# A change to a kernel

A Trainium2 kernel in raw Bass. Each change is traced through the code before it is run; then its result is given, and at the end why.

## The inputs

From the reference program:

~~~python
D_MODEL = 1024
BATCH = 1
SEQ = 1024
DEPTH = 1
DEC_BATCH = 1
DEC_SEQ = 64
PAST_LEN = 512
CHUNK = 64
Q_BLOCK = 128
D_LRU = 1024
N_LRU_HEADS = 8
LRU_HEAD = D_LRU // N_LRU_HEADS
CONV_W = 4
LRU_C = 8.0
N_HEADS = 8
N_KV_HEADS = 2
HEAD_DIM = 128
GROUP = N_HEADS // N_KV_HEADS
D_ATT = N_HEADS * HEAD_DIM
KV_DIM = N_KV_HEADS * HEAD_DIM
N_IDX_HEADS = 8
IDX_DIM = 64
TOPK_MAX = 256
D_MIX = D_LRU + D_ATT
IN_SPLITS = (D_LRU, D_LRU, D_ATT, KV_DIM, KV_DIM, D_ATT, N_IDX_HEADS * IDX_DIM, IDX_DIM, N_IDX_HEADS)
IN_OFFSETS = (1024, 2048, 3072, 3328, 3584, 4608, 5120, 5184)
D_IN = 5192
EPS = 1e-6
kernel_name = "hybrid_rglru_dsa_stream_step"
_drawn_inputs = setup_inputs
def setup_inputs(seed: int = 0) -> dict:
    key = jax.random.key(seed)
    ks = jax.random.split(key, 24)
    f32 = jnp.float32
    nrm = lambda k, s, sc: jax.random.normal(k, s, f32) * sc
    u = jax.random.uniform(ks[20], (DEPTH, D_LRU), f32, 0.9, 0.999)
    p = u ** (1.0 / LRU_C)
    lru_lambda = jnp.log(p) - jnp.log1p(-p)
    return {
        "x_prompt": nrm(ks[0], (BATCH, SEQ, D_MODEL), 1.0),
        "x_sample": nrm(ks[1], (DEC_BATCH, DEC_SEQ, D_MODEL), 1.0),
        "c_prompt": nrm(ks[2], (BATCH, D_MODEL), 1.0),
        "c_sample": nrm(ks[3], (DEC_BATCH, D_MODEL), 1.0),
        "cache_k": nrm(ks[4], (DEPTH, DEC_BATCH, PAST_LEN, N_KV_HEADS, HEAD_DIM), 1.0),
        "cache_v": nrm(ks[5], (DEPTH, DEC_BATCH, PAST_LEN, N_KV_HEADS, HEAD_DIM), 1.0),
        "cache_idx_k": nrm(ks[6], (DEPTH, DEC_BATCH, PAST_LEN, IDX_DIM), 1.0),
        "state_lru_h": nrm(ks[7], (DEPTH, DEC_BATCH, D_LRU), 0.5),
        "state_conv": nrm(ks[8], (DEPTH, DEC_BATCH, CONV_W - 1, D_LRU), 1.0),
        "w_mod": nrm(ks[9], (DEPTH, D_MODEL, 3 * D_MODEL), 0.5 * D_MODEL ** -0.5),
        "b_mod": nrm(ks[10], (DEPTH, 3 * D_MODEL), 0.02),
        "g_norm": 1.0 + nrm(ks[11], (DEPTH, D_MODEL), 0.02),
        "w_in": nrm(ks[12], (DEPTH, D_MODEL, D_IN), D_MODEL ** -0.5),
        "conv_w": nrm(ks[13], (DEPTH, CONV_W, D_LRU), CONV_W ** -0.5),
        "conv_b": nrm(ks[14], (DEPTH, D_LRU), 0.02),
        "w_r": nrm(ks[15], (DEPTH, N_LRU_HEADS, LRU_HEAD, LRU_HEAD), LRU_HEAD ** -0.5),
        "b_r": nrm(ks[16], (DEPTH, N_LRU_HEADS, LRU_HEAD), 0.02),
        "w_i": nrm(ks[17], (DEPTH, N_LRU_HEADS, LRU_HEAD, LRU_HEAD), LRU_HEAD ** -0.5),
        "b_i": nrm(ks[18], (DEPTH, N_LRU_HEADS, LRU_HEAD), 0.02),
        "lru_lambda": lru_lambda,
        "g_a": 1.0 + nrm(ks[19], (DEPTH, D_LRU), 0.02),
        "g_b": 1.0 + nrm(ks[21], (DEPTH, D_ATT), 0.02),
        "w_out": nrm(ks[22], (DEPTH, D_MIX, D_MODEL), D_MIX ** -0.5),
        "g_final": 1.0 + nrm(ks[23], (D_MODEL,), 0.02),
    }
def setup_inputs(seed=0):
    import zlib
    import numpy as np
    out = dict(_drawn_inputs(seed))
    spreads = {}
    factors = {'g_norm': 2.771, 'b_r': 8.0, 'b_i': 7.042, 'g_a': 8.0, 'g_b': 8.0, 'g_final': 2.902}
    for name, (base, spread) in spreads.items():
        noise = np.random.default_rng([zlib.crc32(name.encode()), seed]).standard_normal(out[name].shape)
        drawn = base * np.exp(spread * noise) if base else spread * noise
        out[name] = __import__('jax').numpy.asarray(drawn.astype(out[name].dtype))
    for name, factor in factors.items():
        out[name] = (out[name] * factor).astype(out[name].dtype)
    return out
~~~

## The kernel

This version passes the check below. Parts that the changes do not touch are left out, as marked.

~~~python
import concourse.bass as bass
import concourse.mybir as mybir
import numpy as np
from concourse.alu_op_type import AluOpType as ALU
F32 = mybir.dt.float32
F32R = mybir.dt.float32r
BF16 = mybir.dt.bfloat16
ACT = mybir.ActivationFunctionType
P = 128
D = 1024
KT = D // P
T_PROMPT = 1024
T_SAMPLE = 64
S0 = T_PROMPT + 4
TP = S0 + T_SAMPLE
NCH = 3
CH = TP // NCH
# ... lines 18 to 29 left out
NT = 9
ROUND_ONE_TILES = (7, 6, 5, 4, 3, 2)
XA, ZA, QQ, KK, VV, ZB, IQ, IK = 0, 1024, 2048, 3072, 3328, 3584, 4608, 5120
V_SHIFT, V_SCALE, V_GATE, V_GN, V_CW, V_CB, V_LAM, V_BR, V_BI, V_GA, V_GB, V_H0, V_SC, V_DECAY, NVEC = (
    0, 8, 16, 24, 32, 64, 72, 80, 88, 96, 104, 112, 120, 144, 160)
J_IQ, J_Q, J_K, J_V, J_LRU, J_ZB, J_END = 1, 5, 13, 15, 17, 33, 41
S_LRU, S_ZB = 17, 49
SETS_PER_STEP = 4
def tile_at(i):
    return (i * P, P) if i < NT - 1 else (S0, T_SAMPLE)
# ... lines 40 to 125 left out
TURN_BANK_USERS = [step for step in attention_order() if step[0] in ("turn", "row")]
def turn_bank(kind, n):
    return 4 + TURN_BANK_USERS.index((kind, n)) % 2
# ... lines 129 to 142 stand in the diff
LAST_ROUNDS = 3
FIRST_TILES = (7, 6)
FIRST_ROUNDS = (7, 7, 7, 6, 6, 6)
# ... lines 146 to 150 left out
def build(nc, a):
    def sem(name):
        return nc.alloc_semaphore(name)
    base = (nc.sbuf_base + 31) // 32 * 32
    def at(name, shape, dt, off):
        return nc.alloc_sbuf_tensor_at(name, shape, dt, offset=off)
    def nbytes(shape, dt):
        n = 2 if dt == BF16 else 4
        for s in shape[1:]:
            n *= s
        return (n + 31) // 32 * 32
    class Zone:
        def __init__(self, start):
            self.start = self.end = start
        def take(self, name, shape, dt):
            t = at(name, shape, dt, self.end)
            self.end += nbytes(shape, dt)
            assert self.end <= nc.sbuf_usable_end, (name, self.end)
            return t
    keep = Zone(base)
    ident = keep.take("ident", [P, P], F32)
    ones = keep.take("ones", [P, P], F32)
    vec = keep.take("vec", [P, NVEC], F32)
    mod = keep.take("mod", [P, 16, 2], F32)
    shiftscale = keep.take("shiftscale", [P, KT, 2], F32)
    gate_cols = keep.take("gate_cols", [P, KT, 2], F32)
    silc = keep.take("silc", [P, KT, 2], F32)
# ... lines 178 to 180 left out
    soft = keep.take("soft", [P, 4, KT], F32)
# ... lines 182 to 185 left out
    rstd = keep.take("rstd", [P, 3, NT], F32)
# ... lines 187 to 189 left out
    held = soft[:, 0, 0:1]
    lasts = keep.take("lasts", [P, 8, 8], F32)
    lasts_t = keep.take("lasts_t", [64, P], F32)
    hsq = keep.take("hsq", [P, TP], F32)
    zone_scores = keep.end
    scores = keep.take("scores", [P, SCORES], F32)
    zone_h = keep.end
    zh = Zone(zone_h)
# ... lines 198 to 207 stand in the diff
    zone_wsplit = zw.end
    w_hi = zw.take("w_hi", [P, 2, KT, P], F32R)
    w_lo = zw.take("w_lo", [P, 2, KT, P], F32R)
    zone_s = zw.end
    zs = Zone(zone_s)
    stage = zs.take("stage", [P, 2, TP], F32)
    zone_x = zs.end
    z = Zone(zone_x)
    x_in = z.take("x_in", [P, NT, D], F32)
    x_t = z.take("x_t", [P, KT, TP], F32)
    vrows = z.take("vrows", [P, 2, P], F32)
    z = Zone(zone_x)
    iq_parts = z.take("iq_parts", [P, NH, TP], F32R)
# ... lines 221 to 227 left out
    padded = z.take("padded", [P, TP + 4], F32)
    conv = z.take("conv", [P, TP], F32)
    conv_hi = z.take("conv_hi", [P, TP], F32R)
    conv_lo = z.take("conv_lo", [P, TP], F32R)
    gate_r = z.take("gate_r", [P, TP], F32)
    gate_i = z.take("gate_i", [P, TP], F32)
    decay_t = z.take("decay_t", [P, TP], F32)
    tanh_t = z.take("tanh_t", [P, TP], F32)
    mult = z.take("mult", [P, TP], F32)
    hidden = z.take("hidden", [P, TP], F32)
    silu_z = z.take("silu_z", [P, TP], F32)
    y_a = z.take("y_a", [P, TP], F32)
# ... lines 240 to 268 left out
    probs_a = z.take("probs_a", [P, 4, D], F32)
    o_norm = z.take("o_norm", [P, 512], F32)
    probs_c = at("probs_c", [P, 8, 2 * P], F32, zone_scores)
    probs_b = at("probs_b", [P, 4, D], F32, zone_wsplit)
    z = Zone(zone_h)
    woa_hi = z.take("woa_hi", [P, KT, D], F32R)
    woa_lo = z.take("woa_lo", [P, KT, D], F32R)
    zone_pt = z.end
    pt_hi = z.take("pt_hi", [P, 2, 512], F32R)
    wo_raw = at("wo_raw", [P, 2, D], F32, zone_w)
    z = Zone(zone_x)
    wob_hi = z.take("wob_hi", [P, KT, D], F32R)
    wob_raw = at("wob_raw", [P, KT, D], F32, z.end)
    wob_lo = z.take("wob_lo", [P, KT, D], F32R)
    gf_rows = z.take("gf_rows", [P, D], F32)
    z = Zone(zone_bias + nbytes([P, bias_at(2)], BF16))
    acc = [z.take("acc0", [P, D], F32), z.take("acc1", [P, D], F32), at("acc2", [P, D], F32, zone_pt)]
    x_res = at("x_res", [P, 2, D], F32, zone_w)
    y_fin = at("y_fin", [P, 2, D], F32, zone_s)
# ... lines 288 to 291 left out
    gate_rows = z.take("gate_rows", [P, 2, D], F32)
    y_raw = z.take("y_raw", [P, 2, KT, P], F32)
    ps = nc.alloc_psum_tensor("ps", [P, 8, 512], F32)
    q_s = nc.dram_tensor("q_scratch", [NH, P, TP], F32, kind="Internal").ap()
    k_s = nc.dram_tensor("k_scratch", [NKV, P, TP], F32, kind="Internal").ap()
    zb_s = nc.dram_tensor("zb_scratch", [NH, P, TP], F32, kind="Internal").ap()
    y_s = nc.dram_tensor("y_scratch", [2, KT, P, TP], F32, kind="Internal").ap()
    w_in = a["w_in"].rearrange("l (k p) n -> p (l k) n", p=P)
    w_mod = a["w_mod"].rearrange("l (p k) n -> p (l k) n", k=KT)
    w_out = a["w_out"].rearrange("l (k p) n -> (l k) p n", p=P)
    def f32(ap):
        return ap.bitcast(F32)
    def row_slice(ap, i):
        p, s = ap
        return p[i * P:(i + 1) * P] if i < NT - 1 else s
    x_rows = (a["x_prompt"].rearrange("b t d -> (b t) d"), a["x_sample"].rearrange("b t d -> (b t) d"))
    y_rows = (a["y_prompt"].rearrange("b t d -> (b t) d"), a["y_sample"].rearrange("b t d -> (b t) d"))
# ... lines 309 to 315 stand in the diff
    set_ready = sem("set_ready")
    set_read = sem("set_read")
    const_done = sem("const_done")
    const_zero = sem("const_zero")
    vec_t = sem("vec_t")
    vec_done = sem("vec_done")
    init_done = sem("init_done")
    silc_done = sem("silc_done")
# ... lines 324 to 332 stand in the diff
    mod_ready = sem("mod_ready")
    mod_step = sem("mod_step")
    h_full = sem("h_full")
    h_hi_done = sem("h_hi_done")
    h_lo_done = sem("h_lo_done")
    h_lo_pool = sem("h_lo_pool")
    soft_act = sem("soft_act")
# ... lines 340 to 440 left out
    with block:
        @block.sync
        def _(sp):
            def load_w(j, col, width=P):
                if not isinstance(j, int) or j >= 2:
                    sp.wait_ge(w_lo_done, j - 1)
                slot = load_w.slot
                load_w.slot = 1 - slot
                sp.dma_start(w_raw[:, slot, :, 0:width], w_in[:, :, bass.ds(col, width)]).then_inc(w_landed[slot], 16)
            load_w.slot = 0
            def rows(r0, n, ap, tile=0):
# ... lines 452 to 462 stand in the diff
            rows(V_CB, 8, a["conv_b"].rearrange("l (r c) -> (l r) c", c=P))
            rows(V_LAM, 8, a["lru_lambda"].rearrange("l (r c) -> (l r) c", c=P))
# ... lines 465 to 468 left out
            rows(V_H0, 8, a["state_lru_h"].rearrange("l b (r c) -> (l b r) c", c=P))
            rows(0, 24, a["state_conv"].rearrange("l b j (r c) -> (l b j r) c", c=P), 1)
# ... lines 471 to 484 stand in the diff
                        "l b (s p) d -> p (l b s) d", p=P)).then_inc(cik_in, 16)
            sp.wait_ge(ik_read, 2)
# ... lines 487 to 490 left out
            load_w(J_Q, QQ)
            load_w(J_Q + 1, QQ + P)
# ... lines 493 to 495 left out
            with sp.Fori(0, 4) as i:
                for u in range(2):
                    load_w(i * 2 + (J_Q + 2 + u), i * (2 * P) + (QQ + P * (2 + u)))
# ... lines 499 to 504 left out
            for m in range(4):
                j = J_K + m
                if m < 2:
                    load_w(j + 2, KK + P * (m + 2))
                    sp.wait_ge(set_read, 3 * j + 3)
                    sp.dma_start(k_s[m], stage[:, j % 2, :]).then_inc(staged[j % 2], 16)
                else:
                    load_w(j + 2, XA if m == 2 else ZA)
# ... lines 513 to 526 left out
            def load_gate_block(i):
                if not isinstance(i, int) or i > 0:
                    sp.wait_ge(gate_ready, i)
                sp.dma_start(wg_raw[:, :, :], w_mod[:, :, bass.ds(i * P + 2 * D, P)]).then_inc(wg_in, 16)
# ... lines 531 to 552 left out
            def load_keys():
                sp.wait_ge(v_lo_done, 2)
                for g in range(NKV):
                    sp.dma_start(k_raw[:, g, 0:T_PROMPT], k_s[g, :, 0:T_PROMPT]).then_inc(k_in, 16)
                    sp.dma_start(k_raw[:, g, T_PROMPT + PAST:], k_s[g, :, S0:]).then_inc(k_in, 16)
# ... lines 558 to 671 left out
            sp.dma_start(gf_rows[:, :], a["g_final"].rearrange("(b d) -> b d", b=1).broadcast_to([P, D])).then_inc(gf_in, 16)
# ... lines 673 to 692 left out
        def _(pool):
            pool.memset(ident[:, :], 0.0).then_inc(const_zero, 1)
            pool.wait_ge(const_zero, 1)
            pool.affine_select(out=ident[:, :], in_=ident[:, :], compare_op=ALU.not_equal, fill=1.0, base=0,
                               pattern=[[-1, P]], channel_multiplier=1).then_inc(const_done, 1)
            pool.memset(ones[:, :], 1.0).then_inc(const_done, 1)
            pool.memset(x_t[:, :, T_PROMPT:S0], 0.0).then_inc(const_done, 1)
            pool.memset(hsq[:, :], 0.0).then_inc(hsq_step, 1)
            def split_w(j, slot, width=P):
                pool.wait_ge(w_hi_done, j + 1)
                pool.tensor_tensor(w_lo[:, slot, :, 0:width], w_raw[:, slot, :, 0:width],
                                   f32(w_hi[:, slot, :, 0:width]), ALU.subtract).then_inc(w_lo_done, 1)
            split_w(0, 0, 72)
            split_w(1, 1)
            for k in POOL_LOW:
                pool.wait_ge(h_hi_done, k + 1)
                pool.tensor_tensor(h_lo[:, k, :], x_t[:, k, :], f32(h_hi[:, k, :]), ALU.subtract).then_inc(h_lo_pool, 1)
# ... lines 710 to 712 left out
            for u, (i, h, p_) in enumerate(INDEX_UNITS):
# ... lines 714 to 726 left out
                else:
                    pool.tensor_tensor(r, r, weights, ALU.mult).then_inc(pool_added, 1)
                    pool.wait_ge(pool_added, 2 * v + 1)
                    pool.tensor_tensor(out, out, r, ALU.add).then_inc(pool_added, 1)
# ... lines 731 to 736 left out
            def split_gates(i):
                pool.wait_ge(gw_hi_done, i + 1)
                pool.tensor_tensor(gw_lo[:, :, :], gw_raw[:, :, :], f32(gw_hi[:, :, :]), ALU.subtract).then_inc(gw_lo_done, 1)
            def split_conv(i):
                pool.wait_ge(conv_hi_done, i + 1)
                pool.tensor_tensor(conv_lo[:, :], conv[:, :], f32(conv_hi[:, :]), ALU.subtract).then_inc(conv_lo_done, 1)
# ... lines 743 to 745 left out
            def square_hidden(i):
# ... lines 747 to 749 left out
                pool.tensor_tensor(hsq[:, :], hsq[:, :], mult[:, :], ALU.add).then_inc(hsq_step, 1)
# ... lines 751 to 763 left out
            def scale_zb(m):
                slot = (J_ZB + m) % 2
                pool.wait_ge(set_read, 3 * (S_ZB + m) + 3 if m else 3 * (S_ZB - 2) + 3)
                pool.tensor_tensor(stage[:, slot, :], stage[:, slot, :],
                                   vec[:, V_GB + m:V_GB + m + 1].broadcast_to([P, TP]), ALU.mult).then_inc(zb_scaled, 1)
            def split_q(p_):
# ... lines 770 to 773 left out
                pool.tensor_tensor(q_lo[:, heads, 0:rows_], q_raw[:, heads, 0:rows_], f32(q_hi[:, heads, 0:rows_]),
                                   ALU.subtract).then_inc(q_lo_done, 1)
# ... lines 776 to 779 left out
            for m in range(1, KT):
# ... lines 781 to 783 left out
                if m == 3:
                    pool.wait_ge(v_hi_done, 2)
                    pool.tensor_tensor(v_lo[:, 0:12, :], v_raw[:, 0:12, :], f32(v_hi[:, 0:12, :]),
                                       ALU.subtract).then_inc(v_lo_done, 1)
                    pool.tensor_tensor(v_lo[0:T_SAMPLE, 12, :], v_raw[0:T_SAMPLE, 12, :],
                                       f32(v_hi[0:T_SAMPLE, 12, :]), ALU.subtract).then_inc(v_lo_done, 1)
                if m == 5:
                    pool.wait_ge(k_hi_done, 1)
                    pool.tensor_tensor(k_lo[:, 0, :], k_raw[:, 0, :], f32(k_hi[:, 0, :]), ALU.subtract).then_inc(k_lo_done, 1)
                if m == 6:
                    split_q(0)
            def split_y(e):
                rows_ = tile_at(OUT_ORDER[e][0])[1]
                pool.wait_ge(y_hi_done, e + 1)
                pool.tensor_tensor(y_lo[:, e % 2, :, 0:rows_], y_raw[:, e % 2, :, 0:rows_],
                                   f32(y_hi[:, e % 2, :, 0:rows_]), ALU.subtract).then_inc(y_lo_done, 1)
            pool.wait_ge(ssa_ready, 1)
            pool.memset(hsq[:, :], 0.0).then_inc(osum, 1)
            for kind, n in attention_order():
                if kind == "head":
# ... lines 804 to 807 left out
                    if n % GROUP == GROUP - 1 and 0 <= k < KT:
                        pool.wait_ge(wo_hi_done, k + 1)
                        pool.tensor_tensor(woa_lo[:, k, :], wo_raw[:, k % 2, :], f32(woa_hi[:, k, :]),
                                           ALU.subtract).then_inc(wo_lo_done, 1)
                elif kind == "prep":
                    split_y(n)
                elif kind == "out":
                    t0, r = tile_at(PASSES[n][0])
                    pool.wait_ge(o_sq_done, n + 1)
                    pool.tensor_tensor(o_sq[:, 0:2 * r], o_sq[:, 0:2 * r], o_sq[:, 2 * r:4 * r], ALU.add).then_inc(osum, 1)
                    pool.wait_ge(osum, 3 * n + 2)
                    pool.tensor_tensor(o_sq[:, 0:r], o_sq[:, 0:r], o_sq[:, r:2 * r], ALU.add).then_inc(osum, 1)
                    pool.wait_ge(osum, 3 * n + 3)
                    pool.tensor_tensor(hsq[:, t0:t0 + r], hsq[:, t0:t0 + r], o_sq[:, 0:r], ALU.add).then_inc(osum, 1)
# ... lines 822 to 824 left out
        def _(act):
            act.wait_ge(c_in, 32)
            nc.scalar.activation(silc[:, :, :], craw[:, :, :].rearrange("p b k -> p k b"), ACT.Silu).then_inc(silc_done, 1)
            act.wait_ge(init_done, 1)
            def square_x(i):
# ... lines 830 to 833 left out
                nc.scalar.activation(stage[0:n, i % 2, 0:D], x_in[0:n, i, :], ACT.Square,
                                     accum_out=ssq[0:n, 0, i:i + 1]).then_inc(sq_done, 1)
            def root(n, rows_=P, cols=slice(0, NT)):
                act.wait_ge(rs_step, 6 * n + 1)
                nc.scalar.activation(norm_q[0:rows_, cols], norm_v[0:rows_, cols], ACT.Sqrt).then_inc(rs_sqrt, 1)
            def read_turned(i):
# ... lines 840 to 842 left out
                nc.scalar.activation(x_t[:, :, t0:t0 + n],
                                     ps[:, b:b + 2, :].rearrange("p b (k t) -> p (b k) t", t=P)[:, :, 0:n],
                                     ACT.Copy).then_inc(xt_read, 1)
            for i in EARLY_TILES:
                square_x(i)
            root(0, P, slice(0, len(EARLY_TILES)))
            square_x(4)
            for i in range(4):
# ... lines 851 to 860 stand in the diff
                act.wait_ge(w_landed[slot], loads * 16)
                if s_before is not None:
                    act.wait_ge(set_ready, s_before)
                nc.scalar.activation(w_hi[:, slot, :, 0:width], w_raw[:, slot, :, 0:width], ACT.Copy).then_inc(w_hi_done, 1)
            split_w(0, 1, None, 72)
            split_w(1, 1)
# ... lines 867 to 872 stand in the diff
                    b = 3 * (read_set.parity) + c
                    d = dst[0:m, CH * c:CH * (c + 1)]
                    if bias is None:
# ... lines 876 to 889 left out
            for m in range(4):
                j = J_IQ + m
# ... lines 892 to 970 left out
            def first_tap(i):
# ... lines 972 to 976 left out
                nc.scalar.activation(conv[:, :], padded[:, 0:TP], ACT.Identity, bias=ccol(V_CB),
                                     scale=ccol(V_CW)).then_inc(tap0, 1)
# ... lines 979 to 986 left out
            def lru_step(i, last):
# ... lines 988 to 1003 left out
                nc.scalar.activation(decay_t[:, :], gate_r[:, :], ACT.Exp, scale=gcol(V_DECAY + 8)).then_inc(decays, 1)
# ... lines 1005 to 1159 left out
            for t in range(NT):
# ... lines 1161 to 1164 left out
                root(4 + t, rows_, slice(t, t + 1))
                for _ in range(2):
                    if e < 2 * NT:
                        split_y(e)
                        e += 1
# ... lines 1170 to 1222 stand in the diff
                    if not first:
                        pe.wait_ge(set_read, s * 3 + (c + 1 - 6))
                    out = ps[0:width, 3 * project.parity + c, 0:CH]
                    for k in range(KT):
                        cols = slice(CH * c, CH * (c + 1))
                        x = split3(k, w_hi[:, slot, k, 0:width], w_lo[:, slot, k, 0:width],
                                   h_hi[:, k, cols], h_lo[:, k, cols], out, k == 0, k == KT - 1)
# ... lines 1230 to 1236 stand in the diff
                    pe.wait_ge(h_lo_pool, POOL_LOW.index(k) + 1)
                else:
                    pe.wait_ge(h_lo_done, k + 1 - sum(q < k for q in POOL_LOW))
                for j in range(2):
                    width = (72, P)[j]
                    for c in range(NCH):
                        cols = slice(CH * c, CH * (c + 1))
                        x = split3(k, w_hi[:, j, k, 0:width], w_lo[:, j, k, 0:width], h_hi[:, k, cols], h_lo[:, k, cols],
# ... lines 1245 to 1252 stand in the diff
            pe.wait_ge(set_read, 3)
            pe.wait_ge(vec_done, 1)
            for i in range(NT):
# ... lines 1256 to 1259 left out
                x = nc.tensor.transpose(ps[0:n, 7, c:c + 72], stage[0:72, 0, t0:t0 + n], ident[0:72, 0:72])
                if i in (4, NT - 1):
                    x.then_inc(ik_t, 1)
            for m in range(1, 4):
                j = J_IQ + m
# ... lines 1265 to 1267 left out
            for u, (i, h, p_) in enumerate(INDEX_UNITS):
# ... lines 1269 to 1278 left out
                if q_step_after(u):
                    b, c, k = q_step_after(u)
                    j, cols = J_Q + b, slice(CH * c, CH * (c + 1))
# ... lines 1282 to 1284 left out
                    x = split3(k, w_hi[:, j % 2, k, :], w_lo[:, j % 2, k, :], h_hi[:, k, cols], h_lo[:, k, cols],
# ... lines 1286 to 1316 left out
            def lru_step(i):
# ... lines 1318 to 1323 left out
                for q in range(2):
                    for c in range(NCH):
                        pe.wait_ge(set_read, s0 * 3 + (3 * q + c + 1))
                        cols = slice(CH * c, CH * (c + 1))
# ... lines 1328 to 1349 left out
            nc.tensor.transpose(ps[0:64, 7, 0:P], lasts[:, :, :].rearrange("p v b -> p (v b)"), ident[:, :]).then_inc(lasts_ready, 1)
# ... lines 1351 to 1358 left out
            def out_step_of(e, k):
# ... lines 1360 to 1363 left out
                for q in range(2):
                    cols = slice(512 * q, 512 * (q + 1))
# ... lines 1366 to 1378 left out
            def logits_of(n):
# ... lines 1380 to 1388 left out
                for q in range((keys + 511) // 512):
                    off, w = 512 * q, min(512, keys - 512 * q)
                    cols = slice(k0 + off, k0 + off + w)
# ... lines 1392 to 1395 left out
            for c in range(NCH):
                pe.wait_ge(set_read, 3 * (S_ZB + 7) + c + 1 - 6)
                cols = slice(CH * c, CH * (c + 1))
# ... lines 1399 to 1410 left out
            for kind, n in attention_order():
# ... lines 1412 to 1435 left out
                elif kind == "mix":
# ... lines 1437 to 1446 left out
                    kt, cols = key // P, slice(P * g, P * (g + 1))
# ... lines 1448 to 1475 left out
            def gate_as_rows(b):
                pe.wait_ge(diag_done, 8 * (b + 1))
                for k in range(KT):
                    x = nc.tensor.matmul(ps[:, 4 + 2 * b + k // 4, P * (k % 4):P * (k % 4 + 1)], ones[:, :],
# ... lines 1480 to 1500 left out
        def _(dve):
# ... lines 1502 to 1504 left out
            V.tensor_copy(vec[:, 0:V_DECAY], ps[:, 5, 0:V_DECAY]).then_inc(vec_done, 1)
            dve.wait_ge(vec_done, 1)
            def inv_rms(n, src, dst, rows_=P, cols=slice(0, NT)):
                v, q, t = norm_v[0:rows_, cols], norm_q[0:rows_, cols], norm_t[0:rows_, cols]
                src, dst = src[0:rows_, cols], dst[0:rows_, cols]
                V.tensor_scalar(v, src, 1.0 / D, EPS, ALU.mult, ALU.add).then_inc(rs_step, 1)
# ... lines 1511 to 1516 left out
                dve.wait_ge(rs_step, 6 * n + 4)
                V.tensor_scalar(t, t, -0.5, 1.5, ALU.mult, ALU.add).then_inc(rs_step, 1)
# ... lines 1519 to 1542 stand in the diff
                steps[0] += 1
                ins.then_inc(soft_step, 1)
                dve.wait_ge(soft_step, steps[0])
            e_, s_, q_, p_ = (soft[:, n, :] for n in range(4))
            soft_next(V.tensor_scalar(s_, e_, 2.0, None, ALU.add))
# ... lines 1548 to 1551 left out
            for d in (13, 11, 9, 7, 5, 3):
                soft_next(V.scalar_tensor_tensor(p_, p_, 1.0 / d, q_, ALU.add, ALU.mult))
            soft_next(V.scalar_tensor_tensor(p_, p_, 1.0, s_, ALU.add, ALU.mult))
            soft_next(V.tensor_scalar(q_, vec[:, V_LAM:V_LAM + 8], -1.0, 0.0, ALU.mult, ALU.max))
# ... lines 1556 to 1594 stand in the diff
            for src, k0, n in ((stage[0:IDX, 0, 0:T_PROMPT], 0, T_PROMPT), (ps[0:IDX, 6, :], T_PROMPT, PAST),
                               (stage[0:IDX, 0, S0:TP], T_PROMPT + PAST, T_SAMPLE)):
                cols = slice(k0, k0 + n)
                V.tensor_copy(ik_hi[0:IDX, cols], src).then_inc(ik_parts, 1)
                V.tensor_copy(ik_hi[IDX:P, cols], src).then_inc(ik_parts, 1)
                dve.wait_ge(ik_parts, n_ik + 1)
                V.tensor_tensor(ik_lo[0:IDX, cols], src, f32(ik_hi[0:IDX, cols]), ALU.subtract).then_inc(ik_parts, 1)
                V.tensor_tensor(ik_lo[IDX:P, cols], src, f32(ik_hi[0:IDX, cols]), ALU.subtract).then_inc(ik_parts, 1)
# ... lines 1603 to 1606 left out
            lower, upper = slice(0, IDX), slice(IDX, P)
            for m in range(4):
                j = J_IQ + m
# ... lines 1610 to 1614 left out
                V.tensor_tensor(iq_parts[upper, 2 * m, :], src[lower], f32(iq_parts[lower, 2 * m, :]),
                                ALU.subtract).then_inc(iq_done, 1)
                V.tensor_tensor(iq_parts[lower, 2 * m + 1, :], src[upper], f32(iq_parts[upper, 2 * m + 1, :]),
                                ALU.subtract).then_inc(iq_done, 1)
# ... lines 1619 to 1621 left out
            V.memset(soft[:, 3, 0:1], 0.0).then_inc(select, 1)
            dve.wait_ge(iw_done, 2)
            for u, (i, h, p_) in enumerate(INDEX_UNITS):
# ... lines 1625 to 1633 left out
                else:
                    dve.wait_ge(index_added, v - len(pieces_of(i)) + 1)
                    x = V.scalar_tensor_tensor(out, relu[0:rows_, v % 3, 0:n], iw[0:rows_, i, h:h + 1], out,
                                               ALU.mult, ALU.add)
# ... lines 1638 to 1676 left out
            V.memset(soft[:, 1, 0:1], 0.0).then_inc(lru, 1)
            V.memset(soft[:, 2, 0:1], 0.0).then_inc(ya_out, 1)
            def col(v, i):
                return vec[:, bass.ds(i + v, 1)]
            def other_taps(i):
# ... lines 1682 to 1684 left out
                for j in range(1, 4):
                    V.scalar_tensor_tensor(conv[:, :], padded[:, j:j + TP], col(V_CW + 8 * j, i), conv[:, :],
                                           ALU.mult, ALU.add).then_inc(taps, 1)
                    dve.wait_ge(taps, i * 3 + (j + 1))
            def lru_step(i, last):
                select_round(EARLY, i * PER_STEP + n_select)
                dve.wait_ge(decays, i * 2 + 2)
                V.scalar_tensor_tensor(mult[:, :], mult[:, :], 1.0, tanh_t[:, :], ALU.add, ALU.mult).then_inc(mult_sq, 1)
# ... lines 1693 to 1696 left out
                V.memset(decay_t[:, S0 - 1:S0], 0.0).then_inc(lru, 1)
# ... lines 1698 to 1701 left out
                V.tensor_copy(mult[:, S0 - 1:S0], col(V_H0, i)).then_inc(lru, 1)
                dve.wait_ge(lru, i * 7 + 5)
                dve.wait_ge(hsq_step, i * 2 + 1)
                V.tensor_tensor_scan(hidden[:, :], decay_t[:, :], mult[:, :], 0.0, ALU.mult, ALU.add).then_inc(lru, 1)
                dve.wait_ge(lru, i * 7 + 6)
                V.tensor_copy(lasts[:, 6:8, bass.ds(i, 1)],
                              hidden[:, T_PROMPT - 1:TP:TP - T_PROMPT].unsqueeze(2)).then_inc(lru, 1)
# ... lines 1709 to 1723 left out
            V.tensor_tensor(gate_cols[:, :, :], ps[:, 7, 0:16].rearrange("p (m b) -> p m b", b=2),
                            vec[:, V_GATE:V_GATE + 8].unsqueeze(2).broadcast_to([P, 8, 2]), ALU.add).then_inc(gate_read, 1)
# ... lines 1726 to 1743 left out
            V.tensor_tensor(k_lo[:, 1, :], k_raw[:, 1, :], f32(k_hi[:, 1, :]), ALU.subtract).then_inc(k_lo_dve, 1)
# ... lines 1745 to 1773 left out
            def scale_first(t):
# ... lines 1775 to 1779 left out
                V.tensor_scalar(acc[t % 3][r, :], banks(e, r), rstd[r, 1, t:t + 1], None, ALU.mult).then_inc(a_scaled, 1)
# ... lines 1781 to 1783 left out
            for kind, n in attention_order():
                if kind == "head":
# ... lines 1786 to 1794 left out
                    V.tensor_tensor_reduce(probs_of(n)[0:rows_, 0:keys], src, bias[0:rows_, bias_at(i):bias_at(i) + keys],
                                           -SM_SCALE, -NEG, ALU.add, ALU.min, small[0:rows_, 0, c:c + 1]).then_inc(logits, 1)
                elif kind == "turn":
# ... lines 1798 to 1803 left out
                    V.tensor_tensor(pt_lo[0:kr, n % 2, 0:GROUP * rows_], ps[0:kr, turn_bank("turn", n), 0:GROUP * rows_],
                                    f32(pt_hi[0:kr, n % 2, 0:GROUP * rows_]), ALU.subtract).then_inc(pt_lo_done, 1)
# ... lines 1806 to 1830 left out
            def split_wob(k):
                dve.wait_ge(wo_hi_done, KT + k + 1)
                src = wo_raw[:, k % 2, :] if k < 2 else wob_raw[:, k, :]
                V.tensor_tensor(wob_lo[:, k, :], src, f32(wob_hi[:, k, :]), ALU.subtract).then_inc(wob_lo_done, 1)
# ... lines 1835 to 1846 left out
            for t in range(NT):
# ... lines 1848 to 1853 left out
                V.scalar_tensor_tensor(w, banks(e, r), rstd[r, 2, t:t + 1], w, ALU.mult, ALU.add).then_inc(out_step, 1)
# ... lines 1855 to 1860 left out
                V.tensor_tensor(y, w, x_res[r, t % 2, :], ALU.add).then_inc(out_step, 1)
                dve.wait_ge(fin_sq, t + 1)
                inv_rms(4 + t, ssq[:, 0, :], rstd[:, 0, :], rows_, slice(t, t + 1))
                V.scalar_tensor_tensor(y, y, rstd[r, 0, t:t + 1], gf_rows[r, :], ALU.mult, ALU.mult).then_inc(fin_done, 1)
# ... lines 1865 to 1893 left out
~~~

## The check

Each version is built for the chip and then run in the instruction-level simulator with its race detector on. The run must end, and the outputs must be finite and agree with the reference within bounds. A version can fail by a data race, a semaphore race, a deadlock, NaN or inf, wrong values, a read of memory that it has not written, or a refusal by the build. The simulator fills memory that was never written with NaN and refuses most reads of bytes that still belong to an earlier tile.

## Change 1, to the kernel above

~~~diff
--- before.py
+++ after.py
@@ -129,14 +129,11 @@
 def turn_bank_user_before(kind, n):
     r = TURN_BANK_USERS.index((kind, n))
     return TURN_BANK_USERS[r - 2] if r >= 2 else None
-MOD_CHUNKS = 8
-MOD_CH = 2 * D // MOD_CHUNKS
-DVE_CHUNKS = (3, 4)
-PE_CHUNKS = tuple(m for m in range(MOD_CHUNKS) if m not in DVE_CHUNKS)
-DVE_COLS = slice(MOD_CH * DVE_CHUNKS[0], MOD_CH * (DVE_CHUNKS[-1] + 1))
+MOD_PAIRS = 4
+MOD_CH = D // MOD_PAIRS
 EARLY_TILES = (0, 1, 2, 3)
 LATE_TILES = (4, 5, 6, 7, 8)
-POOL_LOW = (2, 5)
+POOL_LOW = (1, 3, 5, 7)
 SHARED_ROUNDS = TOPK_S // 8
 Q_ROUNDS = 12
 TOPK_ROUNDS = TOPK_P // 8
@@ -198,10 +195,9 @@
     h_hi = zh.take("h_hi", [P, KT, TP], F32R)
     h_lo = zh.take("h_lo", [P, KT, TP], F32R)
     z = Zone(zone_scores)
-    x_diags = z.take("x_diags", [P, NT, P], F32)
-    mod_rows = z.take("mod_rows", [P, 2 * D], F32)
-    mod_acc = z.take("mod_acc", [P, 2, MOD_CH * len(DVE_CHUNKS)], F32)
-    w_mod_raw = at("w_mod_raw", [P, KT, 2 * D], F32, zone_h)
+    mod_acc = z.take("mod_acc", [P, MOD_PAIRS, 2, MOD_CH], F32)
+    w_shift = [at(f"w_shift{m}", [P, KT, MOD_CH], F32, zone_h + nbytes([P, 2, TP], F32) * m) for m in range(MOD_PAIRS)]
+    w_scale = [at(f"w_scale{m}", [P, KT, MOD_CH], F32, zone_h + nbytes([P, KT + 2 * m, TP], F32)) for m in range(MOD_PAIRS)]
     zone_w = zh.end
     zw = Zone(zone_w)
     w_raw = zw.take("w_raw", [P, 2, KT, P], F32)
@@ -309,7 +305,8 @@
     vec_in = sem("vec_in")
     c_in = sem("c_in")
     x_in_s = [sem(f"x_in{i}") for i in range(NT)]
-    wmod_in = [sem(f"wmod_in{i}") for i in range(MOD_CHUNKS)]
+    shift_in = [sem(f"shift_in{i}") for i in range(MOD_PAIRS)]
+    scale_in = [sem(f"scale_in{i}") for i in range(MOD_PAIRS)]
     w_landed = [sem(f"w_landed{i}") for i in range(2)]
     w_hi_done = sem("w_hi_done")
     w_lo_done = sem("w_lo_done")
@@ -324,9 +321,7 @@
     sq_done = sem("sq_done")
     rs_step = sem("rs_step")
     rs_sqrt = sem("rs_sqrt")
-    x_diag = sem("x_diag")
-    mod_chunk = sem("mod_chunk")
-    mod_rows_done = sem("mod_rows_done")
+    x_scaled = sem("x_scaled")
     mod_acc_step = sem("mod_acc_step")
     xt_ready = sem("xt_ready")
     xt_read = sem("xt_read")
@@ -452,11 +447,10 @@
                 sp.dma_start(vrows[r0:r0 + n, tile, :], ap).then_inc(vec_in, 16)
             sp.dma_start(craw[:, 0, :], a["c_prompt"].rearrange("b (p k) -> p (b k)", k=KT)).then_inc(c_in, 16)
             sp.dma_start(craw[:, 1, :], a["c_sample"].rearrange("b (p k) -> p (b k)", k=KT)).then_inc(c_in, 16)
-            def load_mod(m):
-                cols = slice(MOD_CH * m, MOD_CH * (m + 1))
-                sp.dma_start(w_mod_raw[:, :, cols], w_mod[:, :, cols]).then_inc(wmod_in[m], 16)
-            load_mod(0)
-            load_mod(1)
+            def load_pair(m):
+                sp.dma_start(w_scale[m][:, :, :], w_mod[:, :, D + MOD_CH * m:D + MOD_CH * (m + 1)]).then_inc(scale_in[m], 16)
+                sp.dma_start(w_shift[m][:, :, :], w_mod[:, :, MOD_CH * m:MOD_CH * (m + 1)]).then_inc(shift_in[m], 16)
+            load_pair(0)
             rows(V_SHIFT, 24, a["b_mod"].rearrange("l (r c) -> (l r) c", c=P))
             rows(V_GN, 8, a["g_norm"].rearrange("l (r c) -> (l r) c", c=P))
             rows(V_CW, 32, a["conv_w"].rearrange("l j (r c) -> (l j r) c", c=P))
@@ -471,14 +465,14 @@
             for i in range(NT):
                 n = tile_at(i)[1]
                 sp.dma_start(x_in[0:n, i, :], row_slice(x_rows, i)).then_inc(x_in_s[i], 16)
-                if i == 3:
-                    load_mod(2)
-            for m in range(3, MOD_CHUNKS):
-                load_mod(m)
             load_w(0, IK, 72)
+            load_w(J_IQ, IQ)
+            for m in range(1, MOD_PAIRS):
+                load_pair(m)
             for m in range(4):
-                load_w(J_IQ + m, IQ + P * m)
-                if m == 0:
+                if m > 0:
+                    load_w(J_IQ + m, IQ + P * m)
+                else:
                     sp.wait_ge(h_lo_done, KT - len(POOL_LOW))
                     sp.wait_ge(h_lo_pool, len(POOL_LOW))
                     sp.dma_start(cache_ik[:, :, :], a["cache_idx_k"].rearrange(
@@ -851,10 +845,6 @@
                 square_x(5 + i)
                 read_turned(i)
             root(1, P, slice(len(EARLY_TILES), NT))
-            act.wait_ge(vec_done, 1)
-            nc.scalar.activation(soft[:, 0, :], vec[:, V_LAM:V_LAM + 8], ACT.Abs).then_inc(soft_act, 1)
-            act.wait_ge(soft_act, 1)
-            nc.scalar.activation(soft[:, 0, :], soft[:, 0, :], ACT.Exp, scale=-1.0).then_inc(soft_act, 1)
             for i in LATE_TILES:
                 read_turned(i)
             def split_w(slot, loads, s_before=None, width=P):
@@ -867,6 +857,10 @@
             for k in range(KT):
                 act.wait_ge(h_full, 2 * k + 2)
                 nc.scalar.activation(h_hi[:, k, :], x_t[:, k, :], ACT.Copy).then_inc(h_hi_done, 1)
+            act.wait_ge(vec_done, 1)
+            nc.scalar.activation(soft[:, 0, :], vec[:, V_LAM:V_LAM + 8], ACT.Abs).then_inc(soft_act, 1)
+            act.wait_ge(soft_act, 1)
+            nc.scalar.activation(soft[:, 0, :], soft[:, 0, :], ACT.Exp, scale=-1.0).then_inc(soft_act, 1)
             def read_set(s, dst, func, m=P, bias=None):
                 for c in range(NCH):
                     act.wait_ge(set_ready, s * 3 + (c + 1))
@@ -1170,53 +1164,46 @@
         @block.tensor
         def _(pe):
             pe.wait_ge(silc_done, 1)
-            def mod_part(m):
-                pe.wait_ge(wmod_in[m], 16)
-                n = PE_CHUNKS.index(m)
-                if n >= 2:
-                    pe.wait_ge(mod_rows_done, n - 1)
-                for k in range(KT):
-                    x = nc.tensor.matmul(ps[0:2, 6 + n % 2, 0:MOD_CH], silc[:, k, :],
-                                         w_mod_raw[:, k, MOD_CH * m:MOD_CH * (m + 1)],
+            def shift_part(m):
+                pe.wait_ge(shift_in[m], 16)
+                if m >= 2:
+                    pe.wait_ge(mod_step, 2 * m - 3)
+                for j in range(2 * m, 2 * m + 2):
+                    cols = slice(P * (j - 2 * m), P * (j - 2 * m + 1))
+                    for k in range(KT):
+                        nc.tensor.matmul(ps[:, 6 + m % 2, 2 * j:2 * j + 2], w_shift[m][:, k, cols], silc[:, k, :],
                                          start=(k == 0), stop=(k == KT - 1))
-                x.then_inc(mod_chunk, 1)
+            def scale_sums(m):
+                pe.wait_ge(mod_acc_step, 16 * (m + 1))
+                for j in range(2 * m, 2 * m + 2):
+                    cols = slice(P * (j - 2 * m), P * (j - 2 * m + 1))
+                    for b in range(2):
+                        c = 16 + 2 * j + b
+                        x = nc.tensor.matmul(ps[:, 6 + m % 2, c:c + 1], mod_acc[:, m, b, cols], ones[:, 0:1], start=True, stop=True)
+                x.then_inc(mod_ready, 1)
             def turn_x(i):
                 n = tile_at(i)[1]
-                pe.wait_ge(x_diag, i + 1)
+                pe.wait_ge(x_scaled, i + 1)
                 if i == 2:
                     pe.wait_ge(vec_done, 1)
                 if i >= 3:
                     pe.wait_ge(xt_read, i - 2)
                 for k in range(KT):
                     b = 2 * (i % 3) + k // 4
-                    x = nc.tensor.matmul(ps[:, b, P * (k % 4):P * (k % 4) + n], x_in[0:n, i, P * k:P * (k + 1)],
-                                         x_diags[0:n, i, 0:n], start=True, stop=True)
+                    x = nc.tensor.transpose(ps[:, b, P * (k % 4):P * (k % 4) + n], x_in[0:n, i, P * k:P * (k + 1)],
+                                            ident[0:n, 0:n])
                 x.then_inc(xt_ready, 1)
-            mod_part(0)
+            shift_part(0)
             pe.wait_ge(const_done, 3)
             pe.wait_ge(vec_in, 16 * 11)
             nc.tensor.transpose(ps[:, 5, 0:120], vrows[0:120, 0, :], ident[0:120, 0:120])
             nc.tensor.transpose(ps[:, 5, 120:144], vrows[0:24, 1, :], ident[0:24, 0:24]).then_inc(vec_t, 1)
-            mod_part(1)
             for i in EARLY_TILES:
                 turn_x(i)
-            mod_part(2)
+            scale_sums(0)
             for i in LATE_TILES:
                 turn_x(i)
-            for m in PE_CHUNKS[3:]:
-                mod_part(m)
-            pe.wait_ge(xt_read, NT)
-            pe.wait_ge(mod_acc_step, 2 * KT)
-            dve_blocks = range(DVE_COLS.start // P, DVE_COLS.stop // P)
-            for m in dve_blocks:
-                for b in range(2):
-                    cols = slice(P * m - DVE_COLS.start, P * (m + 1) - DVE_COLS.start)
-                    nc.tensor.matmul(ps[:, 0, 2 * m + b:2 * m + b + 1], mod_acc[:, b, cols], ones[:, 0:1],
-                                     start=True, stop=True)
-            pe.wait_ge(mod_rows_done, len(PE_CHUNKS))
-            for m in (m for m in range(16) if m not in dve_blocks):
-                x = nc.tensor.transpose(ps[:, 0, 2 * m:2 * m + 2], mod_rows[0:2, P * m:P * (m + 1)], ident[0:2, 0:2])
-            x.then_inc(mod_ready, 1)
+            shift_part(1)
             def project(j, s, slot, width=P, first=False):
                 pe.wait_ge(w_lo_done, j + 1)
                 for c in range(NCH):
@@ -1230,7 +1217,6 @@
                     x.then_inc(set_ready, 1)
                 project.parity = 1 - project.parity
             project.parity = 0
-            pe.wait_ge(mod_step, 1)
             pe.wait_ge(w_lo_done, 2)
             for k in range(KT):
                 if k in POOL_LOW:
@@ -1245,8 +1231,13 @@
                                    ps[0:width, 3 * j + c, 0:CH], k == 0, k == KT - 1)
                         if k == KT - 1:
                             x.then_inc(set_ready, 1)
+                if k % 2 and k < KT - 1:
+                    m = (k + 1) // 2
+                    scale_sums(m)
+                    if m + 1 < MOD_PAIRS:
+                        shift_part(m + 1)
             pe.wait_ge(cik_in, 16)
-            pe.wait_ge(mod_step, 1)
+            pe.wait_ge(mod_step, 2 * MOD_PAIRS)
             for t in range(4):
                 x = nc.tensor.transpose(ps[0:IDX, 6, P * t:P * (t + 1)], cache_ik[:, t, :], ident[:, :])
             x.then_inc(cik_t, 1)
@@ -1519,24 +1510,59 @@
                 dve.wait_ge(rs_step, 6 * n + 5)
                 V.tensor_tensor(dst, dst, t, ALU.mult).then_inc(rs_step, 1)
                 dve.wait_ge(rs_step, 6 * n + 6)
-            def read_mod(m):
-                n = PE_CHUNKS.index(m)
-                dve.wait_ge(mod_chunk, n + 1)
-                V.tensor_copy(mod_rows[0:2, MOD_CH * m:MOD_CH * (m + 1)], ps[0:2, 6 + n % 2, 0:MOD_CH]).then_inc(mod_rows_done, 1)
-            def diag_x(i):
-                V.tensor_scalar(x_diags[:, i, :], ident[:, :], rstd[:, 0, i:i + 1], None, ALU.mult).then_inc(x_diag, 1)
+            def add_scale(m):
+                dve.wait_ge(scale_in[m], 16)
+                for k in range(KT):
+                    for b in range(2):
+                        out, w = mod_acc[:, m, b, :], w_scale[m][:, k, :]
+                        if k == 0:
+                            x = V.tensor_scalar(out, w, silc[:, k, b:b + 1], None, ALU.mult)
+                        else:
+                            dve.wait_ge(mod_acc_step, 16 * m + 2 * k + b - 1)
+                            x = V.scalar_tensor_tensor(out, w, silc[:, k, b:b + 1], out, ALU.mult, ALU.add)
+                        x.then_inc(mod_acc_step, 1)
+            def scale_x(i):
+                n = tile_at(i)[1]
+                V.tensor_scalar(x_in[0:n, i, :], x_in[0:n, i, :], rstd[0:n, 0, i:i + 1], None, ALU.mult).then_inc(x_scaled, 1)
+            dve.wait_ge(silc_done, 1)
             dve.wait_ge(const_done, 3)
-            read_mod(0)
-            read_mod(1)
+            add_scale(0)
             dve.wait_ge(sq_done, len(EARLY_TILES))
             inv_rms(0, ssq[:, 0, :], rstd[:, 0, :], P, slice(0, len(EARLY_TILES)))
             for i in EARLY_TILES:
-                diag_x(i)
+                scale_x(i)
             dve.wait_ge(sq_done, NT)
             inv_rms(1, ssq[:, 0, :], rstd[:, 0, :], P, slice(len(EARLY_TILES), NT))
             for i in LATE_TILES:
-                diag_x(i)
-            read_mod(2)
+                scale_x(i)
+            def take_mod(m):
+                pair = slice(2 * m, 2 * m + 2)
+                dve.wait_ge(mod_ready, m + 1)
+                V.tensor_tensor(mod[:, :, :].rearrange("p (s j) b -> p s j b", s=2)[:, :, pair, :],
+                                ps[:, 6 + m % 2, 0:32].rearrange("p (s j b) -> p s j b", s=2, b=2)[:, :, pair, :],
+                                vec[:, 0:16].rearrange("p (s j) -> p s j", s=2)[:, :, pair].unsqueeze(3).broadcast_to([P, 2, 2, 2]),
+                                ALU.add).then_inc(mod_step, 1)
+                dve.wait_ge(mod_step, 2 * m + 1)
+                V.scalar_tensor_tensor(shiftscale[:, pair, :], mod[:, 8 + 2 * m:10 + 2 * m, :], 1.0,
+                                       vec[:, V_GN + 2 * m:V_GN + 2 * m + 2].unsqueeze(2).broadcast_to([P, 2, 2]),
+                                       ALU.add, ALU.mult).then_inc(mod_step, 1)
+                dve.wait_ge(mod_step, 2 * m + 2)
+            def h_low(k):
+                dve.wait_ge(h_hi_done, k + 1)
+                V.tensor_tensor(h_lo[:, k, :], x_t[:, k, :], f32(h_hi[:, k, :]), ALU.subtract).then_inc(h_lo_done, 1)
+            for m in range(MOD_PAIRS):
+                take_mod(m)
+                if m == 0:
+                    dve.wait_ge(xt_read, NT)
+                for k in (2 * m, 2 * m + 1):
+                    for b, cols in ((0, slice(0, S0)), (1, slice(S0, TP))):
+                        V.tensor_scalar(x_t[:, k, cols], x_t[:, k, cols], shiftscale[:, k, b:b + 1], mod[:, k, b:b + 1],
+                                        ALU.mult, ALU.add).then_inc(h_full, 1)
+                for k in (2 * m, 2 * m + 1):
+                    if k not in POOL_LOW:
+                        h_low(k)
+                if m + 1 < MOD_PAIRS:
+                    add_scale(m + 1)
             dve.wait_ge(soft_act, 2)
             steps = [0]
             def soft_next(ins):
@@ -1556,39 +1582,6 @@
             soft_next(V.scalar_tensor_tensor(p_, p_, 2.0, q_, ALU.mult, ALU.add))
             soft_next(V.tensor_scalar(vec[:, V_DECAY:V_DECAY + 8], p_, 8.0, None, ALU.mult))
             soft_next(V.tensor_scalar(vec[:, V_DECAY + 8:V_DECAY + 16], p_, -8.0, None, ALU.mult))
-            for m in DVE_CHUNKS:
-                dve.wait_ge(wmod_in[m], 16)
-            for k in range(KT):
-                for b in range(2):
-                    if k == 0:
-                        x = V.tensor_scalar(mod_acc[:, b, :], w_mod_raw[:, k, DVE_COLS], silc[:, k, b:b + 1], None, ALU.mult)
-                    else:
-                        dve.wait_ge(mod_acc_step, 2 * k + b - 1)
-                        x = V.scalar_tensor_tensor(mod_acc[:, b, :], w_mod_raw[:, k, DVE_COLS], silc[:, k, b:b + 1],
-                                                   mod_acc[:, b, :], ALU.mult, ALU.add)
-                    x.then_inc(mod_acc_step, 1)
-            for m in PE_CHUNKS[3:]:
-                read_mod(m)
-            dve.wait_ge(mod_ready, 1)
-            V.tensor_tensor(mod[:, :, :], ps[:, 0, 0:32].rearrange("p (m b) -> p m b", b=2),
-                            vec[:, 0:16].unsqueeze(2).broadcast_to([P, 16, 2]), ALU.add).then_inc(mod_step, 1)
-            dve.wait_ge(mod_step, 1)
-            V.scalar_tensor_tensor(shiftscale[:, :, :], mod[:, 8:16, :], 1.0,
-                                   vec[:, V_GN:V_GN + 8].unsqueeze(2).broadcast_to([P, 8, 2]),
-                                   ALU.add, ALU.mult).then_inc(mod_step, 1)
-            dve.wait_ge(mod_step, 2)
-            dve.wait_ge(xt_read, NT)
-            dve.wait_ge(const_done, 3)
-            def h_low(k):
-                dve.wait_ge(h_hi_done, k + 1)
-                V.tensor_tensor(h_lo[:, k, :], x_t[:, k, :], f32(h_hi[:, k, :]), ALU.subtract).then_inc(h_lo_done, 1)
-            for k in range(KT):
-                for b, cols in ((0, slice(0, S0)), (1, slice(S0, TP))):
-                    V.tensor_scalar(x_t[:, k, cols], x_t[:, k, cols], shiftscale[:, k, b:b + 1], mod[:, k, b:b + 1],
-                                    ALU.mult, ALU.add).then_inc(h_full, 1)
-                if k >= 1 and k - 1 not in POOL_LOW:
-                    h_low(k - 1)
-            h_low(KT - 1)
             dve.wait_ge(cik_t, 1)
             dve.wait_ge(set_read, 3)
             n_ik = 0
~~~

### Trace

1. The diff in order, without judgement.
   - Constants: `MOD_PAIRS = 4`, `MOD_CH = 256`, `POOL_LOW = (1, 3, 5, 7)`.
   - Memory: `x_diags` and `mod_rows` go. `mod_acc` becomes [P,4,2,256] at `zone_scores`. `w_shift[m]` and `w_scale[m]` lie over `h_hi` and `h_lo`.
   - Semaphores: `shift_in`, `scale_in` and `x_scaled` replace `wmod_in`, `x_diag`, `mod_chunk` and `mod_rows_done`.
   - SP: `load_pair(0)` comes early, pairs 1 to 3 after `load_w(0)` and `load_w(J_IQ)`.
   - ACT: the two softplus activations move behind the `h_hi` loop.
   - PE: `shift_part` and `scale_sums` use banks 6 and 7; `turn_x` becomes a transpose; both are interleaved with the k loop.
   - DVE: `add_scale`, `scale_x`, `take_mod` and a per-pair production of h.

2. Addresses. TP = 1092, so two rows of h take 2·1092·4 = 8736 bytes. One weight tile takes 8·256·4 = 8192 bytes. `w_shift[m]` starts at 8736m, inside `h_hi[:, 2m:2m+2]`. `w_scale[m]` starts at 34944 + 8736m, inside `h_lo[:, 2m:2m+2]`. Both bases are multiples of 32 and no tiles overlap. `mod_acc` takes 8192 bytes, against 4608 + 8192 + 4096 for the three buffers before it, so space shrinks.

3. Can h overwrite weights still being read? ACT writes `h_hi[:, k]` after `h_full` 2k+2. DVE raises that after `take_mod(m)`, which waits for `mod_ready` m+1. `scale_sums(m)` raises it on its last matmul, behind `shift_part(m)` on PE. The Trainium skill states that matmuls start and complete in program order, so `w_shift[m]` has been read. `scale_sums(m)` itself waits for `mod_acc_step` 16(m+1), so all sixteen reads of `w_scale[m]` are over too. Pool's odd `h_lo` rows hang on `h_hi_done`, behind the same chain. Each DMA landed before its reader, through a semaphore of its own at 16. No gap remains.

4. `add_scale` counts. For m = 0, k = 1: b = 0 waits for 1, which is the (k=0, b=0) write; b = 1 waits for 2. For k = 7, b = 1 the wait is 14, the (6, 1) write. For m = 3 the final total is 64, as `scale_sums(3)` wants. `silc_done` is waited for before the first read of `silc`. The waits match their producers exactly.

5. In-place scaling of x. `scale_x(i)` writes `x_in[0:n, i, :]`, which ACT squares. For tiles 0 to 3 DVE waits for `sq_done` 4, and ACT issues those four squares first; the late tiles wait for 9. That also proves that the x DMAs landed, since the squares read them. `inv_rms` ends on `rs_step` 6n+6, so `rstd` is complete. The last tile uses n = 64 throughout. `turn_x(i)` waits for `x_scaled` i+1 and transposes with `ident[0:n, 0:n]`, after `const_done` 3. The result is x·rstd transposed, the same quantity the diagonal matmul made.

6. Projection banks: the explicit `pe.wait_ge(xt_read, NT)` and the first `mod_step` wait are gone. Can the first projection matmul overwrite banks 0 to 5 while ACT still reads turned x? At k = 0 PE waits for `h_lo_done` 1. DVE raises that only after `dve.wait_ge(xt_read, NT)` in the m = 0 trip. The removed order is restored through DVE. Bank 5's vector transposes are still guarded by `vec_done` in `turn_x(2)`.

7. Banks 6 and 7. Pair 0 uses bank 6: shift in columns 0..3, scale in 16..19. Pair 1 uses bank 7, columns 4..7 and 20..23. `shift_part(2)` returns to bank 6 and waits for `mod_step` 1, the PSUM read of `take_mod(0)`. `shift_part(3)` waits for 3, the read of `take_mod(1)`; the values are 1, 2 for pair 0 and 3, 4 for pair 1. Each accumulation of eight k finishes before the next `start` in that bank, so clearing bits hurts no open group. The open projection groups are in banks 0 to 5. The cache transposes into bank 6 wait for `mod_step` 8, after every read.

8. `take_mod` operands. `ps[..., 0:32]` as (s j b) addresses 16s + 2j + b, exactly the columns written. `mod` as (s j) b gives rows j and 8 + j. `vec` gives shift in 0..7 and scale in 8..15. Each operand has three free dims; the skill's DVE page mentions three 3-D patterns for a two-tensor layout, which fits. Only one input is PSUM. The `shiftscale` slice reads `mod` rows 8+2m, 9+2m, just written and waited for.

9. The matmul orientation: `w_shift[m][:, k, cols]` (128×128) as stationary and `silc[:, k, :]` as moving give [128, 2] per k, summed over k. For scale, DVE sums over k and the ones column sums over partitions. Both equal c·W for columns 256m onward; the scale DMA starts at D + 256m. The values agree.

10. Is there a cycle between PE's k loop and DVE? After k = 1 PE runs `scale_sums(1)`, needing `mod_acc_step` 32 from `add_scale(1)`. DVE reaches that after `h_low(0)`, which needs only ACT's `h_hi` 0. PE at k = 1 needs Pool's first low part, which needs `h_hi_done` 2, which needs `h_full` 4: issued before. `take_mod(1)` then gets `mod_ready` 2. Middle trip: k = 3 leads to `scale_sums(2)` and `shift_part(3)`; `mod_step` 3 comes from `take_mod(1)`, already passed. Last: after k = 5, `scale_sums(3)` frees `take_mod(3)` for k = 6 and 7. Progress holds.

11. Startup order: PE's late turns stand behind `scale_sums(0)`, which needs `add_scale(0)`, issued by DVE before any x work. ACT's `root(1)` follows `read_turned(3)`, fed by the early turns. SP issues both weight loads without a wait, since j < 2, with slots 0 and 1 as before. Pool's `split_w` waits end once ACT finishes the late turns.

12. Low-part counts. PE waits for `h_lo_done` at k = 0, 2, 4, 6 as 1, 2, 3, 4, and for `h_lo_pool` 1 to 4 at odd k. SP's `KT - len(POOL_LOW)` is 4 and Pool's count 4, so `cache_ik` loads after all reads of `x_t`. DVE's softplus waits for `soft_act` 2, raised by ACT after its `h_hi` loop, which needs nothing later on DVE. Unprinted users of the deleted names cannot be seen.

13. Weighing: the riskiest access is ACT's and Pool's writing of h over the weight tiles, closed by `pe.wait_ge(mod_acc_step, 16 * (m + 1))` with `dve.wait_ge(mod_ready, m + 1)`. No fault was found on any schedule traced, so the version is expected to pass.

Verdict before the run: it passes the check (chance of passing: 88 in 100).

### Result

The version passed the check. It also gave the right result on a Trainium2 chip.

## Why change 1 passed

A near version failed with a data race:

~~~text
PsumBankConflict: PSUM bank conflict (core 0): PE WRITE(ps) and the earlier DVE READ(ps) both use PSUM bank 7, partitions 0-31, and nothing orders them: the earlier instruction is DVE instruction #40 and engine PE is only synchronized with DVE instructions through #39.
Prior Instruction I-7376 : DVE TensorTensor wait:S[mod_ready]>=1 out=[dt.float32@mod_52_set:[[32, 128], [16, 2], [1, 4]]] in=[dt.float32@ps_set+3584:[[4096, 128], [16, 2], [1, 4]], dt.float32@vec_51_set:[[160, 128], [8, 2], [1, 2], [0, 2]]] op=AluOpType.add  update:S[mod_step]++1
[cut]
~~~

From that version to this one:

~~~diff
--- before.py
+++ after.py
@@ -1167,8 +1167,10 @@
             def shift_part(m):
                 pe.wait_ge(shift_in[m], 16)
+                if m >= 2:
+                    pe.wait_ge(mod_step, 2 * m - 3)
                 for j in range(2 * m, 2 * m + 2):
                     cols = slice(P * (j - 2 * m), P * (j - 2 * m + 1))
                     for k in range(KT):
-                        nc.tensor.matmul(ps[:, 7, 2 * j:2 * j + 2], w_shift[m][:, k, cols], silc[:, k, :],
+                        nc.tensor.matmul(ps[:, 6 + m % 2, 2 * j:2 * j + 2], w_shift[m][:, k, cols], silc[:, k, :],
                                          start=(k == 0), stop=(k == KT - 1))
             def scale_sums(m):
@@ -1178,5 +1180,5 @@
                     for b in range(2):
                         c = 16 + 2 * j + b
-                        x = nc.tensor.matmul(ps[:, 7, c:c + 1], mod_acc[:, m, b, cols], ones[:, 0:1], start=True, stop=True)
+                        x = nc.tensor.matmul(ps[:, 6 + m % 2, c:c + 1], mod_acc[:, m, b, cols], ones[:, 0:1], start=True, stop=True)
                 x.then_inc(mod_ready, 1)
             def turn_x(i):
@@ -1538,5 +1540,5 @@
                 dve.wait_ge(mod_ready, m + 1)
                 V.tensor_tensor(mod[:, :, :].rearrange("p (s j) b -> p s j b", s=2)[:, :, pair, :],
-                                ps[:, 7, 0:32].rearrange("p (s j b) -> p s j b", s=2, b=2)[:, :, pair, :],
+                                ps[:, 6 + m % 2, 0:32].rearrange("p (s j b) -> p s j b", s=2, b=2)[:, :, pair, :],
                                 vec[:, 0:16].rearrange("p (s j) -> p s j", s=2)[:, :, pair].unsqueeze(3).broadcast_to([P, 2, 2, 2]),
                                 ALU.add).then_inc(mod_step, 1)
~~~

`shift_part(1)` is the easiest place to break. On PE it follows the late turns with no wait on `mod_step`, while DVE may still be in `take_mod(0)`, which waits only for `mod_ready` 1. What keeps it right is `ps[:, 6 + m % 2, 2 * j:2 * j + 2]`: pair 1 writes bank 7 while pair 0 is read from bank 6.

In the near version all pairs used `ps[:, 7, ...]`. Its message names the DVE read: `S[mod_ready]>=1`, `ps_set+3584` (7 · 512, bank 7), so `take_mod(0)`. The printed part of the message does not name the PE write, but the printed code leaves only `shift_part(1)`: the earlier PE writes to that bank come before `mod_ready` 1, and the later ones stand behind `h_lo_done` 1, which DVE raises after `take_mod(0)`. Pair 0's read covers columns 0..3 and 16..19, pair 1's shift writes 4..7. Disjoint columns do not help: the Trainium skill's PSUM page says that two engines in one bank and quadrant collide, and the message reports the bank.

Returns to a bank carry `pe.wait_ge(mod_step, 2 * m - 3)`: 1 for pair 2, 3 for pair 3. In the printed order those reads are also ordered before through `h_lo_done`: PE waits for 1 at k = 0 and 2 at k = 2, which DVE raises after `take_mod(0)` and `take_mod(1)`. So the alternation is the deciding edit. A version with alternation but without the wait is not run.

The trace in hindsight. The forecast was right. Step 7 decided it: it places pair 0 in bank 6 and pair 1 in bank 7, and recounts the waits of 1 and 3. It did not ask why `shift_part(1)` needs no wait, and step 13 names the overwriting of the weights as the riskiest access instead; the near run points to the bank. Step 5's claim that the squares prove the x loads landed rests on left-out waits in `square_x`, and step 12's cache load on the left-out placement of `cache_ik`. The pass settles for the simulator the doubts about the weight overlay, the operand shapes of step 8, the cycle of step 10 and any leftover use of deleted names; the chip gave the right result.

To carry over. When one PSUM block read is split into pieces so that PE starts the next piece while DVE reads the last, check by bank, not by column, that the first unwaited write goes to another bank and that each return to a bank follows its read.
